# A change to a kernel

A Trainium2 kernel in Tile for eight cores. Each change is traced through the code before it is run; then its result is given, and at the end why.

## The inputs

From the reference program:

~~~python
D_MODEL = 1024
BATCH = 1
SEQ = 1024
DEPTH = 1
GRID_W = 64
CTX_LEN = 256
N_HEADS = 8
N_KV_HEADS = 2
HEAD_DIM = 128
Q_GROUP = N_HEADS // N_KV_HEADS
ATTN_WIDTH = N_HEADS * HEAD_DIM
KV_WIDTH = N_KV_HEADS * HEAD_DIM
ROPE_AXIS_DIM = HEAD_DIM // 2
ROPE_THETA = 10000.0
Q_BLOCK = 128
D_HYENA = D_MODEL // 2
HYENA_ORDER = 2
FILTER_EMB_DIM = 33
FILTER_HIDDEN = 64
FILTER_INNER = 2
DECAY_TARGET = 1e-2
FAST_DECAY_PCT = 0.3
SLOW_DECAY_PCT = 1.5
N_BRANCHES = 2
D_FF = 2816
CONV_W = 3
RMS_EPS = 1e-6
PROJ_WIDTH = ATTN_WIDTH + 2 * KV_WIDTH + (HYENA_ORDER + 1) * D_HYENA + N_BRANCHES * D_MODEL
N_MOD = 6
kernel_name = 'hybrid_gqa_hyena_convffn_prefix_dit'
_first_inputs = setup_float32
~~~

The reference program's inputs, by name, type and shape, before any split over the cores:

~~~text
x: bfloat16 [1, 1024, 1024]
c: bfloat16 [1, 1024]
ctx: bfloat16 [1, 256, 1024]
c_ctx: bfloat16 [1024]
w_mod: bfloat16 [1, 1024, 6144]
b_mod: bfloat16 [1, 6144]
norm1_w: bfloat16 [1, 1024]
norm2_w: bfloat16 [1, 1024]
w_in: bfloat16 [1, 1024, 5120]
b_in: bfloat16 [1, 5120]
q_norm_w: bfloat16 [1, 128]
k_norm_w: bfloat16 [1, 128]
hy_conv_w: bfloat16 [1, 3, 1536]
hy_conv_b: bfloat16 [1, 1536]
filt_w1: bfloat16 [1, 33, 64]
filt_b1: bfloat16 [1, 64]
filt_w_inner: bfloat16 [1, 2, 64, 64]
filt_b_inner: bfloat16 [1, 2, 64]
filt_freq: bfloat16 [1, 64]
filt_w_out: bfloat16 [1, 64, 2048]
hy_skip: bfloat16 [1, 2, 512]
w_attn_out: bfloat16 [1, 1024, 1024]
w_hy_out: bfloat16 [1, 512, 1024]
w_o: bfloat16 [1, 1024, 1024]
b_o: bfloat16 [1, 1024]
w_up: bfloat16 [1, 1024, 5632]
b_up: bfloat16 [1, 5632]
ffn_conv_w: bfloat16 [1, 3, 5632]
ffn_conv_b: bfloat16 [1, 5632]
w_down: bfloat16 [1, 2816, 1024]
b_down: bfloat16 [1, 1024]
final_norm_w: bfloat16 [1024]
~~~

## The kernel

This version passes the check below. Parts that the changes do not touch are left out, as marked.

~~~python
import math
from contextlib import ExitStack
import numpy as np
import ml_dtypes
import concourse.bass as bass
from concourse import mybir
from concourse.kernels.custom_comms.mesh import tile_mesh_allgather_device, tile_mesh_alltoall_device
AF = mybir.ActivationFunctionType
OP = mybir.AluOpType
AX = mybir.AxisListType
BF = mybir.dt.bfloat16
F32 = mybir.dt.float32
# ... lines 13 to 19 left out
def _consts():
# ... lines 21 to 51 left out
    rope = np.stack([rc, rs], 1)
# ... lines 53 to 61 left out
    return dict(dft=dft, rot=rot, dec=dec2, z=z.astype(np.float32), rope=rope.astype(np.float32),
                ident=np.eye(128).astype(bf), perm=perm.astype(bf))
def kernel(tc, ins, outs):
    nc = tc.nc
    V, S, T, P = nc.vector, nc.scalar, nc.tensor, nc.gpsimd
# ... lines 67 to 70 left out
    sb = es.enter_context(tc.sbuf_pool(name="sb", bufs=1))
# ... lines 72 to 85 left out
    cur_ps = [es_ps.enter_context(tc.psum_pool(name="psA", bufs=1)), 8]
    def mmt(name, dt=F32, shape=None):
        return cur_ps[0].tile(shape or [128, 512], dt, name=name, tag="mm", bufs=cur_ps[1])
    es.enter_context(tc.manual_schedule(engines={ET.PE, ET.Activation, ET.DVE, ET.Pool, ET.SP}))
    es_mid = ExitStack()
    mid = es_mid.enter_context(tc.sbuf_pool(name="mid", bufs=1, side=None))
    def t4(name, shape=None):
        return mid.tile(shape or [128, 1024], F32, name=name, tag="t4", bufs=2)
    mhalf = sb.tile([128, 8], F32, name="mhalf")
    V.memset(mhalf[:], -0.5)
    warm = sb.tile([128, 1], F32, name="warm")
    crow = sb.tile([2, 128], BF, name="crow")
    ld(out=crow[0:1], in_=ins["c"][0:1, :])
    ld(out=crow[1:2], in_=ins["c_ctx"][:].unsqueeze(0))
    ident = sb.tile([128, 128], BF, name="ident")
    ald(out=ident[:], in_=K["ident"][:])
    S.activation(out=warm[:], in_=mhalf[:, 0:1], func=AF.Tanh)
    wmod = mid.tile([128, 2048], BF, name="wmod", tag="F8")
    for j in range(4):
        ld(out=wmod[:, 512 * j:512 * j + 512], in_=ins["w_mod"][0, :, 512 * j:512 * j + 512])
    xb = sb.tile([128, 1024], BF, name="xb")
    ld(out=xb[:], in_=ins["x"][0])
    cxb = mid.tile([32, 1024], BF, name="cxb", tag="b2", bufs=4)
# ... lines 109 to 125 left out
    wkv = sb.tile([128, 8, 512], BF, name="wkv", tag="W10")
    for k in range(8):
        ld(out=wkv[:, k], in_=ins["w_in"][0, 128 * k:128 * k + 128, 1024:1536])
    rope = mid.tile([128, 2, 128], F32, name="rope", tag="rope")
    ld(out=rope[:], in_=K["rope"][bass.ds(pid * 128, 128)])
    wn = mid.tile([128, 2, 128], BF, name="wn")
    ld(out=wn[:, 1], in_=ins["k_norm_w"][0:1].to_broadcast([128, 128]))
    ld(out=wn[:, 0], in_=ins["q_norm_w"][0:1].to_broadcast([128, 128]))
# ... lines 134 to 158 left out
    for o in range(2):
        ld(out=skip[:, o], in_=ins["hy_skip"][0, o:o + 1, ch].to_broadcast([128, 64]))
# ... lines 161 to 185 left out
    ld(out=frow[0:6], in_=ins["ffn_conv_w"][0].rearrange("j (a c) -> (j a) c", a=2)[:, fsl])
    ld(out=frow[6:8], in_=ins["ffn_conv_b"][0].rearrange("(a c) -> a c", a=2)[:, fsl])
    ld(out=frow[8:10], in_=ins["b_up"][0].rearrange("(a c) -> a c", a=2)[:, fsl])
    ident2 = sb.tile([14, 14], BF, name="ident2")
    def bias_mm(dst, r, n, start, idt=ident, kr=14):
        T.matmul(dst, idt[0:kr, r:r + 1].to_broadcast([kr, n]), brow[0:kr, :], start=start, stop=not start)
    def rstd(dst, ss, n, inv):
        p = ss.shape[0]
        V.tensor_scalar(out=dst, in0=ss, scalar1=inv, scalar2=1e-6, op0=OP.mult, op1=OP.add)
        P.tensor_tensor(out=dst, in0=dst, in1=mhalf[0:p, 0:n], op=OP.pow)
    hp = []
    for g in range(2):
# ... lines 198 to 219 stand in the diff
    def mlp_setup():
        V.tensor_copy(out=fw1[0:33, 0], in_=fw1b[0:33, 0])
        V.tensor_copy(out=fw1[:, 1:3], in_=fw1b[:, 1:3])
        php = mmt("php", BF, [128, 1024])
        T.transpose(php[:, 0:4], prh, ident[0:4, 0:4])
        V.tensor_copy(out=hcol[:, 0:4], in_=php[:, 0:4])
        V.tensor_scalar(out=fsc[:, 0:1], in0=hcol[0:64, 0:1], scalar1=1.0 / (2 * math.pi), scalar2=None, op0=OP.mult)
        V.tensor_tensor(out=fsc[:, 1:4], in0=hcol[0:64, 1:4], in1=fsc[:, 0:1].to_broadcast([64, 3]), op=OP.mult)
        V.tensor_scalar(out=ident2[:], in0=ident[0:14, 0:14], scalar1=2.0, scalar2=None, op0=OP.mult)
    hid = mid.tile([64, 1026], BF, name="hid")
    V.memset(hid[:, 513:514], 0.0)
    hid0 = mid.tile([64, 128], BF, name="hid0")
    V.memset(hid0[:], 0.0)
    mlp = {"x": zT}
    def mlp_mm(l):
        kk = 33 if l == 0 else 64
        cur = mlp["x"]
        mlp["ps"] = [mmt(f"fps{l}{n}") for n in range(2)]
        for n in range(2):
            T.matmul(mlp["ps"][n][0:64, :], fw1[0:kk, l], cur[0:kk, 512 * n:512 * n + 512], start=True, stop=True)
    def mlp_act(l):
        mlp["y"] = [mid.tile([64, 512], F32, name=f"fy{l}{n}", tag="fy", bufs=2) for n in range(2)]
        for n in range(2):
            S.activation(out=mlp["y"][n][:], in_=mlp["ps"][n][0:64, :], func=AF.Identity, scale=fsc[:, 0:1], bias=fsc[:, 1 + l:2 + l])
    def mlp_red(l):
        for n in range(2):
            y = mlp["y"][n]
            y2 = mid.tile([64, 512], F32, name=f"fz{l}{n}", tag="fz", bufs=1)
            V.tensor_scalar(out=y2[:], in0=y[:], scalar1=MAGIC, scalar2=MAGIC, op0=OP.add, op1=OP.subtract)
            V.tensor_tensor(out=y[:], in0=y[:], in1=y2[:], op=OP.subtract)
    def mlp_sin(l):
        nxt = mid.tile([64, 1024], F32, name=f"fh{l}", tag=("F8", "h8")[l]) if l < 2 else None
        for n in range(2):
            dst = nxt[0:64, 512 * n:512 * n + 512] if l < 2 else hid[:, 514 * n:514 * n + 512]
            S.activation(out=dst, in_=mlp["y"][n][:], func=AF.Sin, scale=6.283185)
        mlp["x"] = nxt
    mall = sb.tile([128, 8, 32], F32, name="mall")
    st = sb.tile([128, 8], F32, name="st")
    xn = mid.tile([128, 1024], BF, name="xn", tag="b2", bufs=4)
    cxn = mid.tile([32, 1024], BF, name="cxn", tag="b2", bufs=4)
    col = sb.tile([128, 64], F32, name="col")
    with tc.collective(replica_groups=G8, shared_outs=[mall[:]], sems=1) as cc:
        cc.remote_dma_broadcast_einops(mall[:], msb[:], remote_sem=cc.sems[0], repeat="R p f -> S p R f")
        S.activation(out=xn[:], in_=xb[:], func=AF.Square, accum_out=st[:, 0:1])
        S.activation(out=cxn[:], in_=cxb[:], func=AF.Square, accum_out=st[0:32, 1:2])
        rstd(st[:, 2:3], st[:, 0:1], 1, 1.0 / 1024)
        rstd(st[0:32, 3:4], st[0:32, 1:2], 1, 1.0 / 1024)
        pcp = mmt("pcp", BF, [128, 1024])
        T.transpose(pcp[:, 0:64], prow[:], ident[0:64, 0:64])
# ... lines 269 to 275 stand in the diff
            T.transpose(xtp[k // 4][:, k % 4, :], xn[:, 128 * k:128 * k + 128], ident[:])
        for k in range(8):
            T.transpose(ctp[:, k, 0:32], cxn[:, 128 * k:128 * k + 128], ident[0:32, 0:32])
        mlp_setup()
        mlp_mm(0)
        cc.wait_inc(cc.sems[0], 16, acquire=[mall[:]])
    hTx = [mid.tile([128, 4, 128], BF, name=f"hTx{i}") for i in range(2)]
    hTc = mid.tile([128, 8, 32], BF, name="hTc")
    mv = sb.tile([128, 2, 8, 2], F32, name="mv")
    mvf = mv[:].rearrange("p j k b -> p (j k) b")
    V.reduce_sum(out=mv[:].rearrange("p j k b -> p (j k b)"), in_=mall[:].rearrange("p r f -> p f r"), axis=AX.X)
    V.tensor_tensor(out=mvf, in0=mvf, in1=col[:, 16:32].unsqueeze(2).to_broadcast([128, 16, 2]), op=OP.add)
    A1 = sb.tile([128, 8, 2], F32, name="A1")
    V.scalar_tensor_tensor(out=A1[:], in0=mv[:, 1], scalar=1.0, in1=col[:, 0:8].unsqueeze(2).to_broadcast([128, 8, 2]), op0=OP.add, op1=OP.mult)
    for k in range(4):
        S.activation(out=hTx[1][:, k, :], in_=xtp[1][:, k, :], func=AF.Identity, scale=A1[:, 4 + k, 0:1], bias=mv[:, 0, 4 + k, 0:1])
        V.tensor_scalar(out=hTx[0][:, k, :], in0=xtp[0][:, k, :], scalar1=A1[:, k, 0:1], scalar2=mv[:, 0, k, 0:1], op0=OP.mult, op1=OP.add)
    htmp = mid.tile([128, 8, 32], F32, name="htmp", tag="fz", bufs=1)
    V.tensor_tensor(out=htmp[:], in0=ctp[:, :, 0:32], in1=A1[:, :, 1:2].to_broadcast([128, 8, 32]), op=OP.mult)
    V.tensor_tensor(out=hTc[:], in0=htmp[:], in1=mv[:, 0, :, 1:2].to_broadcast([128, 8, 32]), op=OP.add)
    hTall = [sb.tile([128, 8, 512], BF, name=f"hTall{i}", tag=f"A8{i}") for i in range(2)]
    hv = [hTall[k // 4][:].rearrange("p r (k t) -> p r k t", k=4)[:, :, k % 4] for k in range(8)]
    kva = sb.tile([128, 8, 640], BF, name="kva", tag="V10")
    kvown = mid.tile([128, 640], BF, name="kvown")
    TB = mid.tile([128, 2, 2, 128], F32, name="TB", tag="TB")
    def mk_tb(i, sc):
        V.scalar_tensor_tensor(out=TB[:, i, 0], in0=rope[:, 0], scalar=sc, in1=wn[:, i], op0=OP.mult, op1=OP.mult)
        rv = rope[:, 1].rearrange("p (a b) -> p a b", b=2)
        wv = wn[:, i].rearrange("p (a b) -> p a b", b=2)
        ov = TB[:, i, 1].rearrange("p (a b) -> p a b", b=2)
        for e in range(2):
            V.scalar_tensor_tensor(out=ov[:, :, e], in0=rv[:, :, e], scalar=sc, in1=wv[:, :, 1 - e], op0=OP.mult, op1=OP.mult)
    def rope_mul(src, nh, i, name):
        t1 = mid.tile([128, 512], F32, name=name + "t1", tag="t4", bufs=2)
        t2 = mid.tile([128, 512], F32, name=name + "t2", tag="t4", bufs=2)
        w = nh * 128
        V.tensor_tensor(out=t1[:, 0:w].rearrange("p (h d) -> p h d", d=128), in0=src.rearrange("p (h d) -> p h d", d=128),
                        in1=TB[:, i, 0:1, :].to_broadcast([128, nh, 128]), op=OP.mult)
        s4 = src.rearrange("p (h a b) -> p h a b", h=nh, b=2)
        q4 = t2[:, 0:w].rearrange("p (h a b) -> p h a b", h=nh, b=2)
        tb4 = TB[:, i, 1].rearrange("p (a b) -> p a b", b=2)
        for e in range(2):
            V.tensor_tensor(out=q4[:, :, :, e], in0=s4[:, :, :, 1 - e], in1=tb4[:, :, e].unsqueeze(1).to_broadcast([128, nh, 64]), op=OP.mult)
        return t1[:, 0:w], t2[:, 0:w]
    def head_ss(src, dst, nh, p):
        for h in range(nh):
            junk = mid.tile([128, 128], BF, name=f"jk{nxt_i()}", tag="jk", bufs=1)
            S.activation(out=junk[0:p, :], in_=src[:, 128 * h:128 * h + 128], func=AF.Square, accum_out=dst[:, h:h + 1])
    qn = mid.tile([128, 1024], BF, name="qn", tag="b2", bufs=4)
    rq = mid.tile([128, 8], F32, name="rq")
    qss = mid.tile([128, 8], F32, name="qss")
    kss = mid.tile([128, 4], F32, name="kss")
    kcst = mid.tile([32, 4], F32, name="kcst")
    kn = mid.tile([128, 256], BF, name="kn")
    kcn = mid.tile([32, 512], BF, name="kcn")
    kcq = mid.tile([32, 256], F32, name="kcq", tag="X", bufs=1)
# ... lines 332 to 339 stand in the diff
        bias_mm(kvps[:], 2, 128, False, kr=10)
        kvcps = mmt("kvcps")
        for k in range(8):
            T.matmul(kvcps[0:32, :], hTc[:, k, :], wkv[:, k, :], start=(k == 0), stop=False)
        bias_mm(kvcps[0:32, :], 2, 32, False, kr=10)
        qps = [mmt(f"qps{n}") for n in range(2)]
        def q_mm(n):
            for k in range(8):
                T.matmul(qps[n][:], hTx[k // 4][:, k % 4, :], wq[:, k, 512 * n:512 * n + 512], start=(k == 0), stop=False)
            bias_mm(qps[n][:], n, 128, False, kr=10)
        def q_post(n):
            head_ss(qps[n][:], qss[:, 4 * n:4 * n + 4], 4, 128)
# ... lines 352 to 371 stand in the diff
            T.transpose(ktp[:, 128 * h:128 * h + 128], kn[:, 128 * h:128 * h + 128], ident[:])
        for h in range(4):
            T.transpose(ktp[:, 256 + 32 * h:288 + 32 * h], kcn[:, 128 * h:128 * h + 128], ident[0:32, 0:32])
        V.tensor_copy(out=kvown[:, 0:256], in_=ktp[:, 0:256])
# ... lines 376 to 399 stand in the diff
    wv_ = wout[:].rearrange("a q c -> a (q c)")
# ... lines 401 to 406 stand in the diff
            s = 2 * t2 + j
            T.matmul(aps[:, 256 * j:256 * j + 128], hid[:, cols(0 if s < 4 else 514, s)], wv_[:, 0:128], start=True, stop=(s != 0))
# ... lines 409 to 414 stand in the diff
                            in1=dec[:, 2 * t2 + j].unsqueeze(2).to_broadcast([128, 2, 2, 64]), op=OP.mult)
        a_ = ab[:, :, 0].rearrange("p j o c -> p j (o c)")
        b_ = ab[:, :, 1].rearrange("p j o c -> p j (o c)")
        P.tensor_tensor(out=hs[:, 0, 2 * t2:2 * t2 + 2], in0=a_, in1=b_, op=OP.add)
        P.tensor_tensor(out=hs[:, 1, 2 * t2:2 * t2 + 2], in0=a_, in1=b_, op=OP.subtract)
    skf = mid.tile([128, 128], F32, name="skf")
    fbx = {}
    def mk_fb():
        FB = fbx["FB"] = mid.tile([128, 4, 8, 128], BF, name="FB", tag="F8")
        P.tensor_tensor(out=FB[:, :, 0], in0=hs[:, 0, 0:4], in1=hs[:, 0, 4:8], op=OP.add)
        V.tensor_tensor(out=FB[:, :, 1], in0=hs[:, 1, 0:4], in1=hs[:, 1, 4:8], op=OP.add)
        P.tensor_tensor(out=FB[:, :, 2], in0=hs[:, 0, 0:4], in1=hs[:, 0, 4:8], op=OP.subtract)
        V.tensor_tensor(out=FB[:, :, 3], in0=hs[:, 1, 0:4], in1=hs[:, 1, 4:8], op=OP.subtract)
        V.tensor_scalar(out=skf[:], in0=skip[:].rearrange("p o c -> p (o c)"), scalar1=1.0 / (2 * L), scalar2=None, op0=OP.mult)
        V.tensor_scalar(out=FB[:, :, 4:8], in0=FB[:, :, 0:4], scalar1=-1.0, scalar2=None, op0=OP.mult)
# ... lines 430 to 432 left out
        stop = j + (1 if st_ > 0 else -1)
        return ap[:, i:(None if stop < 0 else stop):st_, :]
    LO = {(0, 0): (0, 1), (0, 1): (2, 7), (1, 0): (2, 3), (1, 1): (0, 5)}
    HI = {(0, 0): (2, 3), (0, 1): (4, 1), (1, 0): (0, 1), (1, 1): (6, 3)}
    def filt(ph):
        kps = mmt(f"kps{ph}")
        od = ph // 2
        for lh in range(2):
            for tau in range(4):
                for pm in range(2):
                    i, j = (HI if lh else LO)[od, pm]
                    if lh and tau >= 2:
# ... lines 445 to 450 stand in the diff
            m1 = mid.tile([128, 128], F32, name=f"m1_{ph}{lh}", tag="m1", bufs=2)
            S.activation(out=m1[:], in_=p_, func=AF.Copy, scale=rc[2])
            m2 = mid.tile([128, 128], F32, name=f"m2_{ph}{lh}", tag="m2", bufs=2)
            V.scalar_tensor_tensor(out=m2[:], in0=p_, scalar=rc[0], in1=skf[:], op0=OP.mult, op1=OP.add)
            V.scalar_tensor_tensor(out=Kt[:, 0, ph, lh], in0=q_, scalar=rc[1], in1=m2[:], op0=OP.mult, op1=OP.add)
            V.scalar_tensor_tensor(out=Kt[:, 1, ph, lh], in0=q_, scalar=rc[3], in1=m1[:], op0=OP.mult, op1=OP.add)
    uT = mid.tile([128, 8, 192], BF, name="uT")
    hu, htm = {}, {}
    hcb = sb.tile([128, 2], F32, name="hcb")
    def stream(g, h):
        o, n = ((0, 128), (128, 64))[g]
        if h == 0:
            hu[g] = hp[g]
        p = hu[g]
        hps = mmt(f"hps{g}{h}")
        for k in range(8):
            T.matmul(hps[0:n, :], whyt[:, k, o:o + n], hv[k][:, 4 * h:4 * h + 4], start=(k == 0), stop=(k == 7))
        S.activation(out=p[0:n, 1 + 512 * h:513 + 512 * h], in_=hps[0:n, :], func=AF.Identity, bias=hcol[0:n, 4 + g:5 + g])
        if h == 0:
            htm[g] = t4(f"hc{g}")
            V.tensor_scalar(out=hcb[0:n, g:g + 1], in0=hcol[0:n, 4 + g:5 + g], scalar1=hcol[0:n, 7 + 3 * g:8 + 3 * g], scalar2=hcol[0:n, 12 + g:13 + g], op0=OP.mult, op1=OP.add)
        S.activation(out=htm[g][0:n, 512 * h:512 * h + 512], in_=hps[0:n, :], func=AF.Identity, scale=hcol[0:n, 7 + 3 * g:8 + 3 * g], bias=hcb[0:n, g:g + 1])
    def stream_conv(g):
        n = (128, 64)[g]
        p = hu[g]
        w = [hcol[0:n, 6 + 3 * g + j:7 + 3 * g + j] for j in range(3)]
        tmp = htm[g]
        u = mid.tile([128, 1024], BF, name=f"hu{g}", tag="b2", bufs=4)
        V.scalar_tensor_tensor(out=tmp[0:n, :], in0=p[0:n, 0:1024], scalar=w[0], in1=tmp[0:n, :], op0=OP.mult, op1=OP.add)
        V.scalar_tensor_tensor(out=u[0:n, 0:512], in0=p[0:n, 2:514], scalar=w[2], in1=tmp[0:n, 0:512], op0=OP.mult, op1=OP.add)
        V.scalar_tensor_tensor(out=u[0:n, 1023:511:-1], in0=p[0:n, 514:1026], scalar=w[2], in1=tmp[0:n, 512:1024], op0=OP.mult, op1=OP.add)
        hu[g] = u
    def stream_T(g):
        o, n = ((0, 128), (128, 64))[g]
        u = hu[g]
# ... lines 486 to 492 stand in the diff
        X = mid.tile([128, 4, 4, 64], BF, name=f"X{o}", tag="X", bufs=1)
        V.tensor_tensor(out=X[:, :, 0], in0=z[:, 0:4], in1=z[:, 4:8], op=OP.add)
        V.tensor_tensor(out=X[:, :, 2], in0=z[:, 0:4], in1=z[:, 4:8], op=OP.subtract)
        V.tensor_scalar(out=X[:, 2:4, 1], in0=X[:, 2:4, 2], scalar1=-1.0, scalar2=None, op0=OP.mult)
        V.tensor_scalar(out=X[:, 2:4, 3], in0=X[:, 2:4, 0], scalar1=-1.0, scalar2=None, op0=OP.mult)
        hy["X"] = X
    def fwd(o):
        X = hy["X"]
        AB = [mmt(f"A{o}"), mmt(f"B{o}")]
        for ph in range(4):
            for pm in range(2):
                for tau in range(4):
                    x1 = (ph < 2) == (pm == 0)
                    if tau < 2:
                        i, j = (0, 2) if x1 else (2, 0)
                    else:
                        i, j = (0, 1) if x1 else (2, 3)
                    T.matmul(AB[pm][:, 128 * ph:128 * ph + 128], dft[:, pm, tau, 128 * ph:128 * ph + 128], pair(X[:, tau], i, j),
                             start=(tau == 0), stop=(tau == 3))
        hy["AB"] = [a[:].rearrange("p (f l c) -> p f l c", f=4, l=2) for a in AB]
    def prod(o):
        a, b = hy["AB"]
        kc = Kt[:, 0, :, :, 64 * o:64 * o + 64]
        ks = Kt[:, 1, :, :, 64 * o:64 * o + 64]
        pr = mid.tile([128, 4, 4, 2, 64], F32, name=f"pr{o}", tag="h8")
        Y = mid.tile([128, 2, 4, 3, 64], BF, name=f"Y{o}", tag="Y", bufs=1)
        V.tensor_tensor(out=pr[:, 0], in0=a, in1=kc, op=OP.mult)
        V.tensor_tensor(out=pr[:, 1], in0=b, in1=ks, op=OP.mult)
        V.tensor_tensor(out=Y[:, 0, :, 1::-1, :], in0=pr[:, 0], in1=pr[:, 1], op=OP.add)
        V.tensor_tensor(out=pr[:, 2], in0=b, in1=kc, op=OP.mult)
        V.tensor_tensor(out=pr[:, 3], in0=a, in1=ks, op=OP.mult)
        V.tensor_tensor(out=Y[:, 1, :, 1::-1, :], in0=pr[:, 2], in1=pr[:, 3], op=OP.subtract)
        V.tensor_scalar(out=Y[:, :, :, 2], in0=Y[:, :, :, 0], scalar1=-1.0, scalar2=None, op0=OP.mult)
        hy["Y"] = Y
    def inv(o):
        Y = hy["Y"]
        yps = mmt(f"y{o}")
        for tau in range(4):
            for ph in range(4):
                for pm in range(2):
                    first = (ph < 2) == (pm == 0)
                    if tau < 2:
                        i, j = (1, 0) if first else (0, 1)
                    else:
# ... lines 537 to 549 stand in the diff
        g = uT[:, :, 64 * o:64 * o + 64]
        if o == 0:
            V.tensor_tensor(out=zn[:], in0=zn[:], in1=g, op=OP.mult)
            hy["zn"] = zn
        else:
            for half in range(2):
                zv = zn[:, 4 * half:4 * half + 4].rearrange("p (q b) c -> p b q c", q=2)
                gv = g[:, 4 * half:4 * half + 4].rearrange("p (q b) c -> p b q c", q=2)
                ov = zs[:, :, 4 * half:4 * half + 4].rearrange("p q (b u) c -> p b u q c", u=2)
                for u in range(2):
                    d_ = ov[:, :, u] if half == 0 else ov[:, ::-1, u]
                    V.tensor_tensor(out=d_, in0=zv, in1=gv, op=OP.mult)
    gt = []
    def gatep(n):
        if not gt:
            gt.append(mid.tile([128, 2048], BF, name="gt"))
        gps = mmt(f"gps{n}")
        for k in range(8):
            T.matmul(gps[:], hTx[k // 4][:, k % 4, :], wg[n][:, k], start=(k == 0), stop=False)
        bias_mm(gps[:], 6 + n, 128, False)
        S.activation(out=gt[0][:, 512 * n:512 * n + 512], in_=gps[:], func=AF.Tanh, scale=0.5)
# ... lines 571 to 577 stand in the diff
        lq = qT[:, 128 * h:128 * h + 128]
        for n in range(2):
            T.matmul(sc[:, 512 * n:512 * n + 512], lq, kva[:, 4 * n:4 * n + 4, 128 * g:128 * g + 128], start=True, stop=True)
        T.matmul(sc[:, 1024:1280], lq, kcT[:, 0, g, :], start=True, stop=True)
        mx = mid.tile([128, 4], F32, name=f"mx{h}", tag="mx", bufs=3)
        V.reduce_max(out=mx[:, 0:1], in_=sc[:, 0:1280], axis=AX.X)
        V.tensor_scalar(out=mx[:, 1:2], in0=mx[:, 0:1], scalar1=rq[:, h:h + 1], scalar2=-1.0, op0=OP.mult, op1=OP.mult)
# ... lines 585 to 609 stand in the diff
            T.matmul(mps2[:, j:j + 1], wmod2[:, 128 * j:128 * j + 128], cT[:, 0:1], start=True, stop=True)
        V.tensor_copy(out=msb2[:], in_=mps2[:, 0:32])
    msb2 = sb.tile([128, 32], F32, name="msb2")
    mall2 = sb.tile([128, 8, 32], F32, name="mall2")
    mv2 = sb.tile([128, 4, 8], F32, name="mv2")
    A2 = sb.tile([128, 8], F32, name="A2")
    fcol = sb.tile([128, 3, 10], F32, name="fcol")
    V.memset(fcol[:], 0.0)
    fcb = sb.tile([128, 3, 2], F32, name="fcb")
    feb = sb.tile([128, 3, 2, 2], F32, name="feb")
    wao = [sb.tile([128, 4, 1024], BF, name=f"wao{i}", tag=f"A8{i}") for i in range(2)]
    woo = sb.tile([128, 8, 1024], BF, name="woo", tag="B16")
    fnw = sb.tile([128, 1024], BF, name="fnw")
    def ld_w1():
# ... lines 624 to 626 left out
        ld(out=fnw[:], in_=ins["final_norm_w"][:].unsqueeze(0).to_broadcast([128, 1024]))
    def ld_w2():
# ... lines 629 to 631 left out
    def ffn_cols():
        fp_ = mmt("fp_", BF, [128, 3, 10])
        for j in range(3):
            m = (128, 128, 96)[j]
            T.transpose(fp_[0:m, j], frow[:, 128 * j:128 * j + m], ident[0:10, 0:10])
        V.tensor_copy(out=fcol[:, 0:2], in_=fp_[:, 0:2])
        V.tensor_copy(out=fcol[0:96, 2], in_=fp_[0:96, 2])
        V.tensor_tensor(out=fcb[:], in0=fcol[:, :, 0:2], in1=fcol[:, :, 2:4], op=OP.add)
        V.tensor_tensor(out=fcb[:], in0=fcb[:], in1=fcol[:, :, 4:6], op=OP.add)
        V.tensor_tensor(out=fcb[:], in0=fcb[:], in1=fcol[:, :, 8:10], op=OP.mult)
        V.tensor_tensor(out=fcb[:], in0=fcb[:], in1=fcol[:, :, 6:8], op=OP.add)
        for e in range(2):
            V.scalar_tensor_tensor(out=feb[:, :, :, e], in0=fcol[:, :, 4 * e:4 * e + 2], scalar=-1.0, in1=fcol[:, :, 8:10], op0=OP.mult, op1=OP.mult)
    def mk_grow(pool, mk, name, j, fac, tag):
        g = pool.tile([128, 1024], F32, name=name, tag=tag)
        hb_ = pool.tile([128, 2, 8], BF, name=name + "hb")
        V.tensor_copy(out=hb_[:, 0], in_=mv2[:, j])
        V.tensor_tensor(out=hb_[:, 1], in0=mv2[:, j], in1=hb_[:, 0], op=OP.subtract)
        for n in range(2):
            gp = mk(f"gp{name}{n}")
            for q in range(4):
                for i in range(2):
                    T.matmul(gp[:, 128 * q:128 * q + 128], hb_[:, i, 4 * n + q:4 * n + q + 1].to_broadcast([128, 128]), ident[:],
                             start=(i == 0), stop=(i == 1))
            S.activation(out=g[:, 512 * n:512 * n + 512], in_=gp[:], func=AF.Copy, scale=fac)
        return g
    def mod2_ag():
        tile_mesh_allgather_device(tc, mall2[:], msb2[:], "R p f -> S p R f", replica_groups=G8)
    def mod2_post():
        V.reduce_sum(out=mv2[:].rearrange("p j k -> p (j k)"), in_=mall2[:].rearrange("p r f -> p f r"), axis=AX.X)
        V.tensor_tensor(out=mv2[:].rearrange("p j k -> p (j k)"), in0=mv2[:].rearrange("p j k -> p (j k)"), in1=col[:, 32:64], op=OP.add)
        V.scalar_tensor_tensor(out=A2[:], in0=mv2[:, 2], scalar=1.0, in1=col[:, 8:16], op0=OP.add, op1=OP.mult)
    wup = [sb.tile([128, 8, FC], BF, name=f"wup{a}", tag=f"G{a}") for a in range(2)]
    wdn = sb.tile([128, 3, 1024], BF, name="wdn", tag="G2")
    def ld_ffn():
# ... lines 667 to 673 left out
    def a2a_send():
        hya.append(mid.tile([128, 2, 8, 64], BF, name="hya", tag="why"))
        with tc.collective(replica_groups=G8, shared_outs=[hya[0][:]], sems=1) as cc:
            for par in range(2):
                cc.remote_dma_broadcast_einops(hya[0][:, par], hy["zs"][:, par], remote_sem=cc.sems[0], rearrange="R P S F -> S P R F")
            cc.wait_inc(cc.sems[0], 32, acquire=[hya[0][:]])
    who = []
    def ld_who():
        who.append(mid.tile([128, 4, 1024], BF, name="who", tag="F8"))
# ... lines 683 to 688 left out
    cur_ps[0], cur_ps[1] = es_ps.enter_context(tc.psum_pool(name="psB", bufs=1, reuse_waits="tile")), 3
    V.tensor_copy(out=kcT[:].rearrange("p a b (r t) -> p (a b) r t", r=8),
                  in_=kva[:, :, 512:640].rearrange("p r (q t) -> p q r t", q=4))
    def hyena_cols():
        plp = mmt("plp", BF, [128, 1024])
        T.transpose(plp[:, 0:10], prl, ident[32:42, 32:42])
        V.tensor_copy(out=hcol[:, 4:14], in_=plp[:, 0:10])
    def hid_fix():
        V.tensor_copy(out=hid[:, 512:513], in_=hid[:, 1025:1026])
        V.tensor_copy(out=hid0[:, 0:1], in_=hid[:, 0:1])
    score(0)
    vcp = mmt("vcp", BF, [128, 1024])
    for h in range(2):
        for t in range(2):
            T.transpose(vcp[:, (2 * h + t) * 128:(2 * h + t) * 128 + 128], kcT[:, 1, h, 128 * t:128 * t + 128], ident[:])
# ... lines 704 to 734 stand in the diff
        aop = mmt(f"aop{n}")
        for h in range(8):
            T.matmul(aop[:], oT[:, h], wao[h // 4][:, h % 4, sl], start=(h == 0), stop=(h == 7))
        V.scalar_tensor_tensor(out=mix[:, sl], in0=gt[0][:, sl], scalar=1.0, in1=aop[:], op0=OP.add, op1=OP.mult)
    grow1 = mk_grow(mid, mmt, "grow1", 0, 0.5, "hp0")
    es_ps.close()
    es_ps = ExitStack()
    cur_ps[0], cur_ps[1] = es_ps.enter_context(tc.psum_pool(name="psC", bufs=1, reuse_waits="tile")), 8
    hyp = mmt("hyp")
    for q in range(4):
        for par in range(2):
            T.matmul(hyp[:, 128 * q:128 * q + 128], hya[0][:, par, 2 * q:2 * q + 2].rearrange("p a b -> p (a b)"), perm[:, par], start=(par == 0), stop=(par == 1))
    hyT = mid.tile([128, 4, 128], BF, name="hyT", tag="kcT")
    V.tensor_copy(out=hyT[:].rearrange("p a b -> p (a b)"), in_=hyp[:, 0:512])
    mixb = mid.tile([128, 1024], BF, name="mixb", tag="b2", bufs=4)
    mixh = mid.tile([128, 1024], F32, name="mixh", tag="t4", bufs=2)
    mixT = mid.tile([128, 1024], BF, name="mixT", tag="b2", bufs=4)
    for n in range(2):
        sl = slice(512 * n, 512 * n + 512)
        hop = mmt(f"hop{n}")
        for q in range(4):
            T.matmul(hop[:], hyT[:, q], who[0][:, q, sl], start=(q == 0), stop=(q == 3))
        V.scalar_tensor_tensor(out=mixh[:, sl], in0=gt[0][:, 1024 + 512 * n:1536 + 512 * n], scalar=1.0, in1=hop[:], op0=OP.add, op1=OP.mult)
        V.tensor_tensor(out=mixb[:, sl], in0=mix[:, sl], in1=mixh[:, sl], op=OP.add)
    for n in range(2):
        mtp = mmt(f"mtp{n}", BF, [128, 1024])
        for k in range(4 * n, 4 * n + 4):
            T.transpose(mtp[:, 128 * (k % 4):128 * (k % 4) + 128], mixb[:, 128 * k:128 * k + 128], ident[:])
        S.activation(out=mixT[:, 512 * n:512 * n + 512], in_=mtp[:, 0:512], func=AF.Copy)
    xnew = sb.tile([128, 1024], F32, name="xnew")
    x2 = mid.tile([128, 1024], BF, name="x2", tag="b2", bufs=4)
    for n in range(2):
        sl = slice(512 * n, 512 * n + 512)
        wop = mmt(f"wop{n}")
# ... lines 769 to 771 left out
        V.tensor_tensor(out=xnew[:, sl], in0=wop[:], in1=grow1[:, sl], op=OP.mult)
        V.tensor_tensor(out=xnew[:, sl], in0=xnew[:, sl], in1=xb[:, sl], op=OP.add)
        S.activation(out=x2[:, sl], in_=xnew[:, sl], func=AF.Square, accum_out=st[:, 4 + n:5 + n])
    V.tensor_tensor(out=st[:, 6:7], in0=st[:, 4:5], in1=st[:, 5:6], op=OP.add)
    rstd(st[:, 7:8], st[:, 6:7], 1, 1.0 / 1024)
    h2 = [sb.tile([128, 4, 128], BF, name=f"h2{i}") for i in range(2)]
    h2all = [sb.tile([128, 8, 512], BF, name=f"h2all{i}", tag=f"D{i}") for i in range(2)]
    for n in range(2):
        V.tensor_scalar(out=x2[:, 512 * n:512 * n + 512], in0=xnew[:, 512 * n:512 * n + 512], scalar1=st[:, 7:8], scalar2=None, op0=OP.mult)
        x2p = mmt(f"x2p{n}", BF, [128, 8, 128])
        for k in range(4 * n, 4 * n + 4):
            T.transpose(x2p[:, k % 4], x2[:, 128 * k:128 * k + 128], ident[:])
        for k in range(4 * n, 4 * n + 4):
            if n:
                S.activation(out=h2[1][:, k % 4], in_=x2p[:, k % 4], func=AF.Identity, scale=A2[:, k:k + 1], bias=mv2[:, 1, k:k + 1])
# ... lines 787 to 789 left out
    with h2cc as cc:
        for i in range(2):
            cc.remote_dma_broadcast_einops(h2all[i][:], h2[i][:].rearrange("p k t -> p (k t)"), remote_sem=cc.sems[i], repeat="R p f -> S p R f")
        grow2 = mk_grow(sb, mmt, "grow2", 3, 1.0, "V10")
# ... lines 794 to 804 left out
    def up(j):
        m = MS[j]
        pss = [pst(f"ups{j}{a}") for a in range(2)]
        for half in range(2):
            for a in range(2):
                for k in range(4 * half, 4 * half + 4):
# ... lines 811 to 813 left out
    def conv(j, pss):
        m = MS[j]
        for a in range(2):
            u = us[j, a] = fs.tile([128, 1024], F32, name=f"fu{j}{a}", tag="fu", bufs=4)
            p = pss[a][0:m].rearrange("p h t -> p (h t)")
            S.activation(out=u[0:m], in_=p, func=AF.Identity, scale=fcol[0:m, j, 2 + a:3 + a], bias=fcb[0:m, j, a:a + 1])
# ... lines 820 to 822 left out
    def gelu(j):
        m = MS[j]
        S.activation(out=us[j, 0][0:m], in_=us[j, 0][0:m], func=AF.Gelu_apprx_tanh)
        act = acts[j] = fs.tile([128, 1024], BF, name=f"act{j}")
        V.tensor_tensor(out=act[0:m], in0=us[j, 0][0:m], in1=us[j, 1][0:m], op=OP.mult)
    dns = {}
    def down(n, t2, js):
        if js[0] == 0:
            dns[n, t2] = pst(f"dn{n}{t2}")
        d = dns[n, t2]
        for e in range(2):
            t = 2 * t2 + e
# ... lines 835 to 841 left out
    def evac(n, t2):
        for e in range(2):
            if (t2 + e) % 2:
                V.tensor_copy(out=snd[n][:, 2 * t2 + e], in_=dns[n, t2][:, e])
            else:
                S.activation(out=snd[n][:, 2 * t2 + e], in_=dns[n, t2][:, e], func=AF.Copy)
    dps = [None, None]
    def gather(n):
        dps[n] = pst(f"dps{n}")[:, 0]
        bias_mm(dps[n], 12 + n, 128, True)
        for r in range(8):
            T.matmul(dps[n], ident[:], rcv[n][:, r], start=False, stop=(r == 7))
    with tc.collective(replica_groups=G8, shared_outs=[rcv[0][:], rcv[1][:]], sems=2) as cc:
        for t2 in range(2):
            down(0, t2, [0, 1])
        for t2 in range(2):
            down(0, t2, [2])
            evac(0, t2)
        for t2 in range(2, 4):
            down(0, t2, [0, 1, 2])
            evac(0, t2)
        cc.remote_dma_broadcast_einops(rcv[0][:], snd[0][:], remote_sem=cc.sems[0], rearrange="R P S F -> S P R F")
        for t2 in range(4):
            down(1, t2, [0, 1, 2])
            evac(1, t2)
        cc.remote_dma_broadcast_einops(rcv[1][:], snd[1][:], remote_sem=cc.sems[1], rearrange="R P S F -> S P R F")
# ... lines 868 to 873 left out
    for n in range(2):
        sl = slice(512 * n, 512 * n + 512)
        V.tensor_tensor(out=y[:, sl], in0=dps[n], in1=grow2[:, sl], op=OP.mult)
        V.tensor_tensor(out=y[:, sl], in0=y[:, sl], in1=xnew[:, sl], op=OP.add)
        S.activation(out=yb[:, sl], in_=y[:, sl], func=AF.Square, accum_out=s2[:, n:n + 1])
    V.tensor_tensor(out=s2[:, 2:3], in0=s2[:, 0:1], in1=s2[:, 1:2], op=OP.add)
    rstd(s2[:, 3:4], s2[:, 2:3], 1, 1.0 / 1024)
    for n in range(2):
        sl = slice(512 * n, 512 * n + 512)
        V.scalar_tensor_tensor(out=yb[:, sl], in0=y[:, sl], scalar=s2[:, 3:4], in1=fnw[:, sl], op0=OP.mult, op1=OP.mult)
    oall = [sb.tile([128, 8, 512], BF, name=f"oall{n}", tag=("B16", "W10")[n]) for n in range(2)]
    with tc.collective(replica_groups=G8, shared_outs=[oall[0][:], oall[1][:]], sems=2) as cc:
        for n in range(2):
            cc.remote_dma_broadcast_einops(oall[n][:], yb[:, 512 * n:512 * n + 512], remote_sem=cc.sems[n], repeat="R p f -> S p R f")
# ... lines 888 to 893 left out
~~~

## The check

Each version is built for the chip and then run in the instruction-level simulator with its race detector on. The run must end, and the outputs must be finite and agree with the reference within bounds. A version can fail by a data race, a semaphore race, a deadlock, NaN or inf, wrong values, a read of memory that it has not written, or a refusal by the build. The simulator fills memory that was never written with NaN and refuses most reads of bytes that still belong to an earlier tile. Tile gives a tile its slot at its first write; tiles of one tag take their slots in the order in which the code first writes them, while other ready work may be reordered; a deadlock over slots is found when the kernel is built. The race detector takes semaphore waits and drains, with what follows from them, as order. Queue order serves between TensorE's matmuls and transposes, except in the row-tile case below; on another engine it does not order a compute instruction's write after an earlier compute instruction's read, whatever the distance. It also counts as data races, when nothing orders them, two engines on one PSUM bank and 32-partition quadrant, reads included; two matmuls from different row tiles of one tiling mode into one bank and quadrant; and two Pool instructions in which different Q7 cores both read or both write the same 16 partitions, the cores being counted from each operand's start partition. A wait on an engine's compute instruction covers its earlier compute instructions. Most reads of SBUF or PSUM bytes last written under another tensor's name are refused, padding included.

## Change 1, to the kernel above

~~~diff
--- before.py
+++ after.py
@@ -198,22 +198,25 @@
         hp.append(mid.tile([128, 1026], F32, name=f"hp{g}", tag=f"hp{g}"))
         P.memset(hp[g][:, 0:1], 0.0)
         P.memset(hp[g][:, 1025:1026], 0.0)
+    junk_ps = mmt("junk_ps")
+    def warm_pe(n):
+        for _ in range(n):
+            T.matmul(junk_ps[:], ident[:], wmod[:, 0:512], start=True, stop=True)
     cps = mmt("cps", BF, [128, 1024])
     T.transpose(cps[:, 0:2], crow[:], ident[0:2, 0:2])
     cth = sb.tile([128, 4], F32, name="cth")
     S.activation(out=cth[:, 0:2], in_=cps[:, 0:2], func=AF.Tanh, scale=0.5)
+    S.activation(out=warm[:], in_=mhalf[:, 0:1], func=AF.Sin)
     V.tensor_scalar(out=cth[:, 2:4], in0=cth[:, 0:2], scalar1=0.5, scalar2=0.5, op0=OP.mult, op1=OP.add)
     cT = sb.tile([128, 2], BF, name="cT")
     V.tensor_tensor(out=cT[:], in0=cps[:, 0:2], in1=cth[:, 2:4], op=OP.mult)
     mps = mmt("mps")
     for j in range(16):
         T.matmul(mps[:, 2 * j:2 * j + 2], wmod[:, 128 * j:128 * j + 128], cT[:], start=True, stop=True)
+        if j % 4 == 3:
+            warm_pe(1)
     msb = sb.tile([128, 32], F32, name="msb")
     V.tensor_copy(out=msb[:], in_=mps[:, 0:32])
-    junk_ps = mmt("junk_ps")
-    def warm_pe(n):
-        for _ in range(n):
-            T.matmul(junk_ps[:], ident[:], xb[:, 0:512], start=True, stop=True)
     fw1 = mid.tile([64, 3, 64], F32, name="fw1")
     hcol = sb.tile([128, 14], F32, name="hcol")
     fsc = mid.tile([64, 4], F32, name="fsc")
@@ -269,7 +272,7 @@
         V.tensor_copy(out=col[:], in_=pcp[:, 0:64])
         V.tensor_scalar(out=xn[:], in0=xb[:], scalar1=st[:, 2:3], scalar2=None, op0=OP.mult)
         V.tensor_scalar(out=cxn[:], in0=cxb[:], scalar1=st[0:32, 3:4], scalar2=None, op0=OP.mult)
-        warm_pe(6)
+        warm_pe(7)
         xtp = [mmt(f"xtp{i}", BF, [128, 8, 128]) for i in range(2)]
         ctp = mmt("ctp", BF, [128, 8, 128])
         for k in range(8):
@@ -332,8 +335,8 @@
     with tc.collective(replica_groups=G8, shared_outs=[hTall[0][:], hTall[1][:], kva[:]], sems=2) as cc:
         cc.remote_dma_broadcast_einops(hTall[0][:], hTx[0][:].rearrange("p k t -> p (k t)"), remote_sem=cc.sems[0], repeat="R p f -> S p R f")
         mlp_act(0)
+        mlp_red(0)
         mk_tb(1, 1.0)
-        mlp_red(0)
         kvps = mmt("kvps")
         for k in range(8):
             T.matmul(kvps[:], hTx[k // 4][:, k % 4, :], wkv[:, k, :], start=(k == 0), stop=False)
@@ -352,20 +355,20 @@
             t1, t2 = rope_mul(qps[n][:], 4, 0, f"q{n}")
             V.tensor_tensor(out=qn[:, 512 * n:512 * n + 512], in0=t1, in1=t2, op=OP.add)
         head_ss(kvps[:, 0:256], kss[:, 0:2], 2, 128)
+        mlp_sin(0)
         t1, t2 = rope_mul(kvps[:, 0:256], 2, 1, "k")
         rstd(kss[:, 2:4], kss[:, 0:2], 2, 1.0 / 128)
         V.tensor_tensor(out=t1, in0=t1, in1=t2, op=OP.add)
         S.activation(out=kvown[:, 256:512], in_=kvps[:, 256:512], func=AF.Copy)
         head_ss(kvcps[0:32, 0:256], kcst[:, 0:2], 2, 32)
+        V.tensor_tensor(out=kn[:].rearrange("p (h d) -> p h d", d=128), in0=t1.rearrange("p (h d) -> p h d", d=128),
+                        in1=kss[:, 2:4].unsqueeze(2).to_broadcast([128, 2, 128]), op=OP.mult)
         V.tensor_tensor(out=kcq[:].rearrange("p (h d) -> p h d", d=128), in0=kvcps[0:32, 0:256].rearrange("p (h d) -> p h d", d=128),
                         in1=wn[0:32, 1:2, :].to_broadcast([32, 2, 128]), op=OP.mult)
         rstd(kcst[:, 2:4], kcst[:, 0:2], 2, 1.0 / 128)
-        V.tensor_tensor(out=kn[:].rearrange("p (h d) -> p h d", d=128), in0=t1.rearrange("p (h d) -> p h d", d=128),
-                        in1=kss[:, 2:4].unsqueeze(2).to_broadcast([128, 2, 128]), op=OP.mult)
         S.activation(out=kcn[:, 256:512], in_=kvcps[0:32, 256:512], func=AF.Copy)
         V.tensor_tensor(out=kcn[:, 0:256].rearrange("p (h d) -> p h d", d=128), in0=kcq[:].rearrange("p (h d) -> p h d", d=128),
                         in1=kcst[:, 2:4].unsqueeze(2).to_broadcast([32, 2, 128]), op=OP.mult)
-        mlp_sin(0)
         mlp_mm(1)
         ktp = mmt("ktp", BF, [128, 1024])
         for h in range(2):
@@ -376,24 +379,29 @@
         V.tensor_copy(out=kvown[:, 512:640], in_=ktp[:, 256:384])
         cc.remote_dma_broadcast_einops(kva[:], kvown[:], remote_sem=cc.sems[1], repeat="R p f -> S p R f")
         cc.remote_dma_broadcast_einops(hTall[1][:], hTx[1][:].rearrange("p k t -> p (k t)"), remote_sem=cc.sems[0], repeat="R p f -> S p R f")
+        q_mm(0)
         mlp_act(1)
+        mk_tb(0, 128.0 ** -0.5)
         mlp_red(1)
-        q_mm(0)
-        mk_tb(0, 128.0 ** -0.5)
         mlp_sin(1)
         q_post(0)
+        rstd(rq[:, 0:4], qss[:, 0:4], 4, 1.0 / 128)
         mlp_mm(2)
         q_mm(1)
         mlp_act(2)
         mlp_red(2)
         mlp_sin(2)
+        S.activation(out=warm[:], in_=mhalf[:, 0:1], func=AF.Exp)
+        qtp = mmt("qtp", BF, [128, 1024])
+        qT = mid.tile([128, 1024], BF, name="qT", tag="b2", bufs=4)
+        def q_T(n):
+            for h in range(4 * n, 4 * n + 4):
+                T.transpose(qtp[:, 128 * h:128 * h + 128], qn[:, 128 * h:128 * h + 128], ident[:])
+            V.tensor_copy(out=qT[:, 512 * n:512 * n + 512], in_=qtp[:, 512 * n:512 * n + 512])
+        q_T(0)
         q_post(1)
-        rstd(rq[:], qss[:], 8, 1.0 / 128)
-        qtp = mmt("qtp", BF, [128, 1024])
-        for h in range(8):
-            T.transpose(qtp[:, 128 * h:128 * h + 128], qn[:, 128 * h:128 * h + 128], ident[:])
-        qT = mid.tile([128, 1024], BF, name="qT", tag="b2", bufs=4)
-        V.tensor_copy(out=qT[:], in_=qtp[:])
+        rstd(rq[:, 4:8], qss[:, 4:8], 4, 1.0 / 128)
+        q_T(1)
         cc.wait_inc(cc.sems[1], 16, acquire=[kva[:]])
         cc.wait_inc(cc.sems[0], 32, acquire=[hTall[0][:], hTall[1][:]])
     hs = mid.tile([128, 2, 8, 128], F32, name="hs", tag="h8")
@@ -401,6 +409,7 @@
     def cols(o, s):
         c0 = o + 256 * (s % 2) + (s % 4) // 2
         return slice(c0, c0 + 255, 2)
+    pend = {}
     def taps(t2):
         aps = mmt(f"aps{t2}")
         for j in range(2):
@@ -409,6 +418,9 @@
             if s == 0:
                 T.matmul(aps[:, 0:128], hid0[:], wv_[:, 128:256], start=False, stop=True)
             T.matmul(aps[:, 256 * j + 128:256 * j + 256], hid[:, cols(1 if s < 4 else 513, s)], wv_[:, 128:256], start=True, stop=True)
+        pend["taps", t2] = aps
+    def taps_post(t2):
+        aps = pend["taps", t2]
         ab = mid.tile([128, 2, 2, 2, 64], F32, name=f"ab{t2}", tag="fy", bufs=2)
         for j in range(2):
             V.tensor_tensor(out=ab[:, j], in0=aps[:, 256 * j:256 * j + 256].rearrange("p (d o c) -> p d o c", d=2, o=2),
@@ -445,6 +457,9 @@
                         i, j = (i + 4) % 8, (j + 4) % 8
                     T.matmul(kps[:, 256 * lh:256 * lh + 256], dft[:, pm, tau, 128 * ph:128 * ph + 128], pair(fbx["FB"][:, tau], i, j),
                              start=(tau == 0 and pm == 0), stop=(tau == 3 and pm == 1))
+        pend["filt", ph] = kps
+    def filt_post(ph):
+        kps = pend["filt", ph]
         for lh in range(2):
             p_, q_ = kps[:, 256 * lh:256 * lh + 128], kps[:, 256 * lh + 128:256 * lh + 256]
             rc = [rot[:, ph, lh, i:i + 1] for i in range(4)]
@@ -486,7 +501,7 @@
         utp = mmt(f"utp{g}", BF, [128, 8, n])
         for s in range(8):
             T.transpose(utp[:, s, :], u[0:n, cols(0 if s < 4 else 512, s)], ident[0:n, 0:n])
-        V.tensor_copy(out=uT[:, :, o:o + n], in_=utp[:])
+        S.activation(out=uT[:, :, o:o + n], in_=utp[:], func=AF.Copy)
     hy = {}
     def mkX(o):
         z = uT[:, :, 128:192] if o == 0 else hy["zn"][:]
@@ -537,13 +552,15 @@
                         i, j = (1, 2) if first else (2, 1)
                     T.matmul(yps[:, 128 * tau:128 * tau + 128], dft[:, pm, ph, 128 * tau:128 * tau + 128], pair(Y[:, pm, ph], i, j),
                              start=(ph == 0 and pm == 0), stop=(ph == 3 and pm == 1))
+        yv = yps[:].rearrange("p (t e c) -> p t e c", t=4, e=2)
+        db = hy["db"] = mid.tile([128, 4, 64], F32, name=f"db{o}", tag="rope")
+        S.activation(out=db[:], in_=yv[:, :, 1], func=AF.Copy)
         hy["y"] = yps[:].rearrange("p (t e c) -> p t e c", t=4, e=2)
     def gate(o):
         if o == 1:
             zs = hy["zs"] = mid.tile([128, 2, 8, 64], BF, name="zs", tag="TB")
         y = hy["y"]
-        db = mid.tile([128, 4, 64], F32, name=f"db{o}", tag="rope")
-        S.activation(out=db[:], in_=y[:, :, 1], func=AF.Copy)
+        db = hy["db"]
         zn = mid.tile([128, 8, 64], F32, name=f"zn{o}", tag="dec")
         V.tensor_tensor(out=zn[:, 0:4], in0=y[:, :, 0], in1=db[:], op=OP.add)
         V.tensor_tensor(out=zn[:, 4:8], in0=y[:, :, 0], in1=db[:], op=OP.subtract)
@@ -571,7 +588,7 @@
     oT = mid.tile([128, 8, 128], BF, name="oT")
     vctx = mid.tile([128, 2, 2, 128], BF, name="vctx")
     kcT = mid.tile([128, 2, 2, 256], BF, name="kcT", tag="kcT")
-    pes, PTs = {}, {}
+    pes, PTs, ovs, osb = {}, {}, {}, {}
     def score(h):
         g = h // 4
         sc = cur_ps[0].tile([128, 1536], F32, name=f"sc{h}", tag="sc", bufs=1)
@@ -585,25 +602,32 @@
         pe = mid.tile([128, 1280], BF, name=f"pe{h}", tag="pe", bufs=2)
         S.activation(out=pe[:], in_=sc[:, 0:1280], func=AF.Exp, scale=rq[:, h:h + 1], bias=mx[:, 1:2], accum_out=mx[:, 2:3])
         pes[h] = pe, mx
-    def normp(h):
-        pe, mx = pes[h]
+    def ptrans(h):
+        if h == 0:
+            PTs["b"] = sb.tile([128, 2, 10, 128], BF, name="PT", tag="W10")
+        PT = PTs[h] = PTs["b"][:, h % 2]
+        for half in range(2):
+            ptp = cur_ps[0].tile([128, 1024], BF, name=f"ptp{h}{half}", tag="ptp", bufs=2)
+            for i in range(5):
+                c = 5 * half + i
+                T.transpose(ptp[:, 128 * i:128 * i + 128], pes[h][0][:, 128 * c:128 * c + 128], ident[:])
+            S.activation(out=PT[:, 5 * half:5 * half + 5, :].rearrange("p a b -> p (a b)"), in_=ptp[:, 0:640], func=AF.Copy)
+        ovs[h] = ptp[:, 768:1024].bitcast(F32)
+    def pv(h):
+        g, j = h // 4, h % 4
+        mx = pes[h][1]
         V.reciprocal(out=mx[:, 3:4], in_=mx[:, 2:3])
-        V.tensor_scalar(out=pe[:], in0=pe[:], scalar1=mx[:, 3:4], scalar2=None, op0=OP.mult)
-    def ptrans(h, half):
-        g, j = h // 4, h % 4
-        if j == 0 and half == 0:
-            PTs[g] = sb.tile([128, 10, 4, 128], BF, name=f"PT{g}", tag="W10")
-        ptp = cur_ps[0].tile([128, 5, 128], BF, name=f"ptp{h}{half}", tag="ptp", bufs=2)
-        for i in range(5):
-            c = 5 * half + i
-            T.transpose(ptp[:, i, :], pes[h][0][:, 128 * c:128 * c + 128], ident[:])
-        S.activation(out=PTs[g][:, 5 * half:5 * half + 5, j, :], in_=ptp[:], func=AF.Copy)
-    def pv(g):
-        ops = mmt(f"ops{g}")
         for kt in range(10):
-            lv = kva[:, kt, 256 + 128 * g:384 + 128 * g] if kt < 8 else vctx[:, g, kt - 8, :]
-            T.matmul(ops[:], lv, PTs[g][:, kt].rearrange("p a b -> p (a b)"), start=(kt == 0), stop=(kt == 9))
-        S.activation(out=oT[:, 4 * g:4 * g + 4].rearrange("p a b -> p (a b)"), in_=ops[:], func=AF.Copy)
+            rv = kva[:, kt, 256 + 128 * g:384 + 128 * g] if kt < 8 else vctx[:, g, kt - 8, :]
+            T.matmul(ovs[h], PTs[h][:, kt, :], rv, start=(kt == 0), stop=(kt == 9))
+        if j == 0:
+            osb[g] = mid.tile([128, 512], BF, name=f"osb{g}", tag="osb", bufs=2)
+        S.activation(out=osb[g][:, 128 * j:128 * j + 128], in_=ovs[h], func=AF.Copy, scale=mx[:, 3:4])
+    def o_T(g):
+        otp = mmt(f"otp{g}", BF, [128, 1024])
+        for j in range(4):
+            T.transpose(otp[:, 128 * j:128 * j + 128], osb[g][:, 128 * j:128 * j + 128], ident[:])
+        S.activation(out=oT[:, 4 * g:4 * g + 4].rearrange("p a b -> p (a b)"), in_=otp[:, 0:512], func=AF.Copy)
     def mod2_mm():
         mps2 = mmt("mps2")
         for j in range(32):
@@ -704,31 +728,33 @@
     hyena_cols()
     hid_fix()
     V.tensor_copy(out=vctx[:].rearrange("p a b c -> p (a b c)"), in_=vcp[:, 0:512])
-    normp(0)
-    F = [
-        [[lambda: taps(0), lambda: taps(1)], [lambda: taps(2)], [lambda: taps(3), lambda: stream(1, 0), lambda: stream(1, 1)]],
-        [[lambda: stream(0, 0)], [mk_fb], [lambda: stream_conv(1), lambda: stream(0, 1)]],
-        [[lambda: filt(0), mod2_mm], [lambda: stream_T(1)], [lambda: filt(1), ld_w2, mod2_ag]],
-        [[lambda: gatep(0), lambda: filt(2)], [lambda: gatep(1)], [lambda: filt(3), lambda: stream_conv(0), ld_who]],
-        [[lambda: pv(0), lambda: mkX(0)], [lambda: fwd(0)], [lambda: gatep(2), lambda: prod(0), mod2_post]],
-        [[lambda: stream_T(0), lambda: gatep(3)], [ld_ffn, lambda: inv(0)], [lambda: gate(0), lambda: mkX(1), ffn_cols]],
-        [[lambda: fwd(1)], [lambda: prod(1)], [lambda: inv(1)]],
-        [[lambda: gate(1), a2a_send], [], [lambda: pv(1)]],
+    taps(0)
+    taps(1)
+    def seq(*fs_):
+        for f in fs_:
+            if isinstance(f, tuple):
+                f[0](*f[1:])
+            else:
+                f()
+    SLOT = [
+        [[(taps_post, 0), (taps_post, 1), (taps, 2), (taps, 3)], [(taps_post, 2), (taps_post, 3), (stream, 1, 0), (stream, 1, 1)], [mk_fb]],
+        [[(stream_conv, 1), (filt, 0)], [mod2_mm, (filt, 1), (stream, 0, 0), (filt_post, 0)], [mod2_ag]],
+        [[(stream_T, 1), (filt, 2), (filt_post, 1), ld_w2], [(mkX, 0), (filt, 3), (filt_post, 2)], []],
+        [[(fwd, 0), (filt_post, 3)], [(prod, 0), (stream, 0, 1), (gatep, 0), (o_T, 0)], []],
+        [[(stream_conv, 0), (gatep, 1)], [(inv, 0), (stream_T, 0)], [(gate, 0), (mkX, 1)]],
+        [[ld_who, (gatep, 2)], [(fwd, 1), mod2_post, ffn_cols], [(prod, 1)]],
+        [[(gatep, 3), ld_ffn], [(inv, 1)], [(gate, 1), a2a_send]],
+        [[], [], []],
     ]
     for h in range(8):
-        f = F[h]
         if h < 7:
             score(h + 1)
-        for x in f[0]:
-            x()
-        ptrans(h, 0)
-        for x in f[1]:
-            x()
-        ptrans(h, 1)
-        if h < 7:
-            normp(h + 1)
-        for x in f[2]:
-            x()
+        seq(*SLOT[h][0])
+        ptrans(h)
+        seq(*SLOT[h][1])
+        pv(h)
+        seq(*SLOT[h][2])
+    o_T(1)
     mix = mid.tile([128, 1024], F32, name="mix", tag="t4", bufs=2)
     for n in range(2):
         sl = slice(512 * n, 512 * n + 512)
~~~

### Trace

1. Hunks in diff order.
 - 198: `junk_ps` and `warm_pe` move up. The filler matmul now reads `wmod` (tag F8). A Sin is added on `warm`.
 - 269: `warm_pe(7)` replaces `warm_pe(6)`.
 - 332/352: `mlp_red(0)`, `mlp_sin(0)` and the `kn` product change place.
 - 376: `q_mm(0)` and `mk_tb(0)` move. `rq` is made in two halves. `qtp`/`qT` are filled by `q_T(0)` and `q_T(1)`.
 - 401/445: `taps` and `filt` are split into a PE part and a `_post` part. Their PSUM tiles (tag mm, 3 slots in psB) live longer.
 - 486: the `uT` copy goes to ScalarE.
 - 537: `db` is written in `inv`.
 - 571/585: `normp` is gone. `PT` becomes `[128, 2, 10, 128]` (tag W10). `ovs[h]` sits in the tail of a `ptp` bank. `osb` (new tag, 2 slots) and `o_T` are new.
 - 704: `F` becomes `SLOT` with a new per-head loop.

2. Filler matmuls. `T.matmul(junk_ps[:], ident[:], wmod[:, 0:512], ...)` takes bf16 from SBUF and writes 512 fp32, which is one bank. `wmod` is written by four `ld` calls above it. The next F8 tile is `fh0`, first written in `mlp_sin(0)`, after `warm_pe(7)` in code order, so `wmod` is still held when the last filler runs. Nothing reads `junk_ps`.

3. `mlp_sin(0)` moved up. It reads `mlp["y"]`, which is reduced by `mlp_red(0)` before `kvps`. It still precedes `mlp_mm(1)`, which reads `fh0`. The moved `kn` product reads `t1` after the add and `kss[:, 2:4]` after its `rstd`, both above it.

4. Are the halves of `rq` complete before use? `rstd(rq[:, 0:4], qss[:, 0:4], 4, ...)` follows `q_post(0)`, which fills `qss[:, 0:4]`. The second call takes columns 4:8 after `q_post(1)`. `mhalf[0:p, 0:4]` is in range, and both Pool operations start at partition 0, so each core keeps its own partitions. `mk_tb(0, ...)` still comes before `q_post(0)`, which reads `TB[:, 0]`.

5. `qtp` is 2048 bytes, one bank. `q_T(0)` writes columns 0:512 and VectorE copies them; `q_T(1)` then writes 512:1024 of that bank. The Trainium skill says TensorE and VectorE on one bank and quadrant collide even at disjoint columns. Here both accesses are within one tensor, where Tile serialises any same-bank pair of two engines. `qn` columns 0:512 come from `q_post(0)` and 512:1024 from `q_post(1)`, each before its own `q_T`.

6. Can the three mm slots of psB lock up?
 - Start: `vcp`, `plp`, `aps0`; then `aps1` takes the slot of `plp`, which is freed by the `hcol` copy already issued.
 - h=0: `taps_post` 0 and 1 free two slots before `aps2` and `aps3`; both posts follow before `stream(1, 1)` ends.
 - h=1: `kps0`, `mps2` (freed by its own copy), `kps1`, then `hps00` in the slot of `mps2`; `filt_post(0)` follows.
 - h=2: `kps1`, `utp1`, `kps2`, then `filt_post(1)`; `kps3`, then `filt_post(2)`.
 - h=3: `kps3`, `A0`, `B0` make exactly three. `filt_post(3)` needs no further tile, and `prod(0)` then frees A and B.
 - h=4: `gps1`, `y0`, `utp0`; `y0` waits only for `gate(0)`.
 No tile waits for something queued behind it.

7. Hyena order. `mk_fb` follows all four `taps_post` calls. `filt_post(3)` precedes `prod(0)`, which reads all of `Kt`. `mkX(0)` follows `stream_T(1)`, the writer of `uT[:, :, 128:192]`. `gate(0)` and `gate(1)` follow `stream_T(0)`. `db1` is written in `inv(1)`, after `gate(0)` has read `db0`. These orders hold.

8. `ld_w2` at h=2 now precedes `stream(0, 1)` at h=3, which reads `hTall` through `hv`. The `wao` tiles share tags A80 and A81 with `hTall`. The body of `ld_w2` is left out, so what it loads cannot be seen. A load into that slot would wait for the PE read, and that read needs nothing printed from `ld_w2`. No cycle shows in the printed lines.

9. `ptrans(h)`: ten transposes fill two `ptp` tiles, 640 bf16 = 1280 bytes each. `ovs[h] = ptp[:, 768:1024].bitcast(F32)` covers bytes 1536 to 2048 of the second, 128 fp32. The `pv` matmul with `start=True` clears the has_written bits of that bank, not data, and nothing else accumulates in it. The ScalarE copy of columns 0:640 and the matmuls are on the same tensor's bank, so Tile orders them.

10. `pv(h)` arithmetic: keys are contracted, giving queries by 128 dims. `scale=mx[:, 3:4]` is then per query, correct now that `pe` is not normalised. `mx` has 3 slots and `pe` 2; when `score(h + 1)` writes, only head h is still pending.

11. `osb[g]` is written one head at a time: `S.activation(out=osb[g][:, 128 * j:128 * j + 128], in_=ovs[h], ...)` with `j = h % 4`. Head 0 writes columns 0:128, head 1 writes 128:256, head 2 writes 256:384, head 3 writes 384:512. `o_T(g)` transposes all four blocks. Does every call come after four `pv` calls?

12. The loop runs `score(h + 1)`, `seq(*SLOT[h][0])`, `ptrans(h)`, `seq(*SLOT[h][1])`, `pv(h)`, `seq(*SLOT[h][2])`. Row 3 of `SLOT` is `[[(fwd, 0), (filt_post, 3)], [(prod, 0), (stream, 0, 1), (gatep, 0), (o_T, 0)], []]`. So `o_T(0)` is in list 1 and is issued before `pv(3)`. By then `pv(0)`, `pv(1)` and `pv(2)` have run, and `osb[0]` holds columns 0:384 only.

13. In `o_T(0)`, the trip j=3 is `T.transpose(otp[:, 384:512], osb[0][:, 384:512], ident[:])`. The tile exists (made in `pv(0)`), so the Python does not fail with a missing key. Its last 128 columns have no writer earlier in program order. Tile derives dependencies from accesses already traced, so the later ScalarE write by `pv(3)` becomes a write after this read. The transpose cannot be delayed past `pv(3)`. No memset of `osb` exists in the diff. The bytes are either never written or the remains of an earlier tile.

14. The second group is fine: `o_T(1)` stands after the loop, past `pv(7)`. For group 0, no later call repeats `o_T(0)`, so head 3 of `oT` would never be right.

15. Ranking. Steps 2 to 10 leave no race or lock in the printed lines. Step 13 is certain on every schedule and is met at h=3, before any output. The read itself should be refused; were it let through, NaN fill would spread through `oT` to the outputs. The forecast is a failure by reading bytes of `osb[0]` that hold no data of that tile.

Verdict before the run: it reads memory that it has not written, or goes out of bounds (chance of passing: 3 in 100).

### Result

The version produced NaN or inf.

~~~text
concourse.bass_interp.WorkerFailure: Worker process crashed during simulation: 1 (exit code 1), 2 (exit code 1), 3 (exit code 1), 4 (exit code 1), 5 (exit code 1), 6 (exit code 1), 7 (exit code 1), 8 (exit code 1)
Worker 1 raised bass_rust.NonfiniteError: otp0_1109 has 16384 nan elements, 25%
(The other workers' errors are in this exception's `raised`, and on stderr.)
~~~

## Trying a fix

Steps 12 and 13 found it. Workers 1 to 8 crash; Worker 1 names `otp0_1109`: its 16384 nan elements are 128 × 128, the j=3 block, and 25% of the 128 × 512 that `o_T(0)` copies. `o_T(0)` must follow `pv(3)`, so list 2 of row 3 is enough.

~~~diff
--- before.py
+++ after.py
@@ -741,5 +741,5 @@
         [[(stream_conv, 1), (filt, 0)], [mod2_mm, (filt, 1), (stream, 0, 0), (filt_post, 0)], [mod2_ag]],
         [[(stream_T, 1), (filt, 2), (filt_post, 1), ld_w2], [(mkX, 0), (filt, 3), (filt_post, 2)], []],
-        [[(fwd, 0), (filt_post, 3)], [(prod, 0), (stream, 0, 1), (gatep, 0), (o_T, 0)], []],
+        [[(fwd, 0), (filt_post, 3)], [(prod, 0), (stream, 0, 1), (gatep, 0)], [(o_T, 0)]],
         [[(stream_conv, 0), (gatep, 1)], [(inv, 0), (stream_T, 0)], [(gate, 0), (mkX, 1)]],
         [[ld_who, (gatep, 2)], [(fwd, 1), mod2_post, ffn_cols], [(prod, 1)]],
~~~

List 2 runs after `pv(3)`, so all four blocks of `osb[0]` are written before the transposes. The order of the mm tiles is unchanged: `otp0` still follows `gps0` and precedes `gps1`, and it waits only for copies already issued. No space is added. The remaining risk is a fault that the crash hid, such as the earlier `ld_w2` against `stream(0, 1)` or wrong values in the new `pv` layout; neither shows in the printed lines. Chance of passing: 90 in 100.

The patched version passed the check.

The pass confirms that moving `o_T(0)` behind `pv(3)` cures the fault, though the patched version was not run on a chip. It orders no more than the data needs, and `o_T(1)` already stood after the loop. The forecast's "it waits only for copies already issued" is false: of the three mm tiles before `hps01`, `A0` and `B0` are freed by the products in `prod(0)`, which are not copies. Those products, and the copy in `pv(3)` that the last transpose awaits, all stand before `o_T(0)` in program order, so no lock follows.

## Why change 1 failed

The deciding rule is that a tile's bytes must be written earlier in program order than any read whose result is used; it follows from the code order, and that unwritten memory holds NaN is the check's rule. Before the change one `pv(0)` call, in the row after the last `ptrans` of group 0, filled all four heads of `oT`.

On a chip (not run) head 3 of `oT` would hold whatever bytes lay there, and the attention output would be wrong.

The trace in hindsight. The cause was right, but the kind of failure ranked first was not. Steps 12 and 13 decided it.

Step 15 is false in "The read itself should be refused": the read went through, and the simulator stopped on NaN. The same step named NaN as the fallback, "were it let through", but expected it to reach the outputs; it was caught already at `otp0`.

Step 13 left open whether the bytes were "never written or the remains of an earlier tile"; the NaN points to the former.

Step 6 did not list `hps01`, `gps0` and `otp0` among the mm tiles of h=3. Step 8 rested on the left-out body of `ld_w2`. The patched version keeps that call and the order of the mm tiles, and it passed, so those doubts close for the simulator. Step 7 is false in one detail, that `prod(0)` "reads all of `Kt`": it reads only columns 0:64 of each block (`64 * o:64 * o + 64`), and the order that it needs still holds. No second fault showed.

To carry over. When a schedule table is rebuilt so that a per-head producer runs between its lists, check that each consumer of the whole group stands after the last head's producer call, counting the list's position within the loop body as well as its row.
